# A change to a kernel

A Trainium2 kernel in raw Bass. Each change is traced through the code before it is run; then its result is given, and at the end why.

## The inputs

From the reference program:

~~~python
D_MODEL = 1024
BATCH = 1
SEQ = 256
DEPTH = 2
N_A = DEPTH // 2
N_B = DEPTH - N_A
CONV_WIDTH = 31
N_HEADS = 8
HEAD_DIM = 64
V_DIM = 2 * HEAD_DIM
QK_WIDTH = 2 * N_HEADS * HEAD_DIM
V_WIDTH = N_HEADS * V_DIM
N_BUCKETS = 32
MAX_DISTANCE = 128
Q_BLOCK = 128
N_EXPERTS = 16
N_GROUPS = 4
EXPERTS_PER_GROUP = N_EXPERTS // N_GROUPS
TOP_K = 2
D_EXPERT = 512
ALPHA = (2.0 * DEPTH) ** 0.25
BETA = (8.0 * DEPTH) ** -0.25
LN_EPS = 1e-5
DEPTH_2 = 1
N_META = 16
SSD_HEAD_DIM = 64
SSD_INNER = D_MODEL
SSD_HEADS = SSD_INNER // SSD_HEAD_DIM
SSD_GROUPS = 2
SSD_STATE = 128
SSD_CONV = 4
CHUNK = 128
SB_HEAD_DIM = 64
SB_WIDTH = D_MODEL
SB_HEADS = SB_WIDTH // SB_HEAD_DIM
MIX_WIDTH = SSD_INNER + SB_WIDTH
D_FF = 256 * ((8 * D_MODEL // 3 + 255) // 256)
FFN_CONV = 3
EPS = 1e-6
XBC_WIDTH = SSD_INNER + 2 * SSD_GROUPS * SSD_STATE
OFF_Z = 0
OFF_XBC = OFF_Z + SSD_INNER
OFF_DT = OFF_XBC + XBC_WIDTH
OFF_Q = OFF_DT + SSD_HEADS
OFF_K = OFF_Q + SB_WIDTH
OFF_V = OFF_K + SB_WIDTH
def setup_inputs(seed=0):
    out = dict(first_inputs(seed))
    for name, value in second_inputs(seed + 1).items():
        if name != "x":
            out[name + "_2"] = value
    return out
def setup_inputs(seed=0):
    import zlib
    import numpy as np
    out = dict(_drawn_inputs(seed))
    spreads = {}
    factors = {'b_subln_g': 2.852, 'ssd_conv_b_2': 6.832, 'ffn_conv_b_2': 8.0}
    for name, (base, spread) in spreads.items():
        noise = np.random.default_rng([zlib.crc32(name.encode()), seed]).standard_normal(out[name].shape)
        drawn = base * np.exp(spread * noise) if base else spread * noise
        out[name] = __import__('jax').numpy.asarray(drawn.astype(out[name].dtype))
    for name, factor in factors.items():
        out[name] = (out[name] * factor).astype(out[name].dtype)
    return out
~~~

## The kernel

This version passes the check below. Parts that the changes do not touch are left out, as marked.

~~~python
import math
from contextlib import ExitStack
import numpy as np
import concourse.bass as bass
from concourse import mybir
ARENA = 16640
F32 = mybir.dt.float32
ALU = mybir.AluOpType
ACT = mybir.ActivationFunctionType
AX_X = mybir.AxisListType.X
P = 128
D = 1024
KC = D // P
SEQ = 256
META = 16
L = META + SEQ
DEPTH = 2
ALPHA = (2.0 * DEPTH) ** 0.25
LN_EPS = 1e-5
TAPS = 31
HEADS, HD = 8, 64
N_BUCKETS, MAX_DISTANCE = 32, 128
LAMBDA_INIT = 0.8 - 0.6 * math.exp(-0.3 * 1)
MASKED = -1e30
EXPERTS, GROUPS, PER_GROUP, DE = 16, 4, 4, 512
RING = 6
BANKS = 4
# ... lines 28 to 46 left out
]
VEC_COL = {}
for _tile, _rows in enumerate(VEC_ROWS):
    _at = 0
    for _name, _first, _n in _rows:
        VEC_COL.setdefault(_name, _tile * P + _at)
        _at += _n
# ... lines 54 to 60 stand in the diff
    ("ffn_T", 6), ("up", 2 * FC),
]
def first_jobs():
    at, out = 0, {}
    for name, n in JOBS:
        out[name] = at
        at += n
# ... lines 68 to 84 left out
        self.eng, self.sem, self.n = eng, sem, 0
# ... lines 86 to 89 left out
def program(nc, a, out, stop=None):
    ctx = ExitStack()
    def sb(name, *shape):
        return ctx.enter_context(nc.sbuf_tensor(name, list(shape), F32))
    def sem(name):
        return ctx.enter_context(nc.semaphore(name))
    FJ = first_jobs()
    ring = sb("ring", P, RING, 4096)
    x_nat = sb("x_nat", P, 3, D)
    xT = sb("xT", P, KC, L)
# ... lines 100 to 106 left out
    eps_cols = sb("eps_cols", P, 2)
# ... lines 108 to 114 left out
    small = sb("small", P, 64)
    stats = sb("stats", P, 3, 2, 6)
    arena = sb("arena", P, ARENA)
    psum = ctx.enter_context(nc.psum_tensor("psum", [P, 8, 512], F32))
    rel_scratch = nc.dram_tensor("rel_scratch", (HEADS, 3 * P), F32).ap()
    slot_loaded = [sem(f"slot_loaded{i}") for i in range(RING)]
    job_done = sem("job_done")
    bank_free = [sem(f"bank_free{i}") for i in range(BANKS)]
# ... lines 123 to 128 left out
    var_ready, std_ready = sem("var_ready"), sem("std_ready")
    dve_step, act_step = Chain(nc.vector, sem("dve_step")), Chain(nc.scalar, sem("act_step"))
    pool_step = Chain(nc.gpsimd, sem("pool_step"))
    def carve(at, *shape):
        n = int(np.prod(shape))
        assert at + n <= ARENA, (at, n)
        flat = arena[:, at:at + n]
        if len(shape) == 1:
            return flat
        names = "abcd"[:len(shape)]
        return flat.rearrange(f"p ({' '.join(names)}) -> p {' '.join(names)}", **dict(zip(names, shape)))
# ... lines 140 to 142 left out
    def bank(j):
        return psum[:, j % BANKS, :]
    def take_bank(j):
        if j >= BANKS:
            nc.tensor.wait_ge(bank_free[j % BANKS], j // BANKS)
    def job_ready(eng, j):
        eng.wait_ge(job_done, j + 1)
# ... lines 150 to 152 left out
    def products(dst, pairs):
        for n, (lhsT, rhs) in enumerate(pairs):
            last = nc.tensor.matmul(dst, lhsT, rhs, start=(n == 0), stop=(n == len(pairs) - 1))
        return last
    def columns_of(w, at, n=512):
        return w[:, at:at + n].rearrange("(k p) n -> p k n", p=P)
    units = []
    def add_units(name, srcs, last_jobs):
        first = len(units)
        for s, j in zip(srcs, last_jobs):
            units.append((s, ("job", j)))
        unit_at[name] = first
    unit_at = {}
# ... lines 166 to 168 left out
    add_units("pw2", [columns_of(a["a_w_pw2"][0], c) for c in (0, 512)], [FJ["pw2"] + n for n in (1, 3)])
# ... lines 170 to 175 left out
    def add_moe(layer):
        unit_at[f"moe{layer}"] = len(units)
        for e in range(EXPERTS):
            first = group_first(layer, e // PER_GROUP)
            units.append((("gate", layer, e), ("job", first + IN_GROUP["G", e % PER_GROUP])))
            units.append((("up", layer, e), ("job", first + IN_GROUP["U", e % PER_GROUP])))
# ... lines 182 to 190 stand in the diff
    add_units("w_z", [columns_of(w_in, c) for c in (0, 512)], [FJ["z"] + n for n in (3, 7)])
    add_units("w_xbc", [columns_of(w_in, OFF_XBC + c) for c in (0, 512, 1024)], [FJ["xbc"] + n for n in (3, 7, 11)])
    unit_at["w_sb_q"], unit_at["w_sb_k"] = len(units), len(units) + 2
    for n in range(4):
        units.append((columns_of(w_in, (OFF_Q, OFF_K)[n // 2] + 512 * (n % 2)), ("qk", 4 * n + 4)))
    add_units("w_sb_v", [columns_of(w_in, OFF_V + c) for c in (0, 512)], [FJ["sb_v"] + n for n in (3, 7)])
    add_units("w_out", [columns_of(w_out[part * D:part * D + D], half * 512) for half in range(2) for part in range(2)],
              [FJ["w_out"] + n for n in (3, 3, 7, 7)])
    add_units("w_up", [(columns_of(w_up, 2 * P * n, 2 * P), columns_of(w_up, D_FF + 2 * P * n, 2 * P))
                       for n in range(FC // 2)], [FJ["up"] + 4 * n + 3 for n in range(FC // 2)])
    unit_at["w_down"] = len(units)
# ... lines 202 to 207 left out
    slots, before, landed = [], [], []
    for u in range(len(units)):
        if u < unit_at["w_sb_q"]:
            slots.append(u % RING)
        else:
            others = [s % RING for s in range(unit_at["w_sb_q"], unit_at["w_sb_q"] + RING)
                      if s % RING not in (q_slot, k_slot)]
            slots.append(others[(u - unit_at["w_sb_q"]) % len(others)])
        same = [v for v in range(u) if slots[v] == slots[u]]
        before.append(same[-1] if same else None)
        src = units[u][0]
        dmas = 2 if isinstance(src, tuple) and not isinstance(src[0], str) else 1
        landed.append((landed[same[-1]] if same else 0) + 16 * dmas)
    def slot(u):
        return ring[:, slots[u], :]
    def slot_k(u, n=512):
        return slot(u).rearrange("p (k n) -> p k n", n=n)
    def unit_ready(u):
# ... lines 226 to 231 stand in the diff
        def slot_freed(u, i=0):
            if before[u] is None:
                return
# ... lines 235 to 240 stand in the diff
                sp.wait_ge(down_ready, free[1])
            else:
                sp.wait_ge(down_done[free[1]], free[2] + PER_GROUP * i)
        def load(u, src, dst=None):
            sp.dma_start(slot_k(u) if dst is None else dst, src).then_inc(slot_loaded[slots[u]], 16)
        def load_expert(u, kind, layer, e):
            if kind == "down":
                src = a["moe_w_down"][layer, e if isinstance(e, int) else bass.ds(e, 1)]
                src = src.rearrange("(k p) n -> p k n" if isinstance(e, int) else "a (k p) n -> p (a k) n", p=P)
                load(u, src, slot_k(u, D))
# ... lines 251 to 254 left out
        sp.dma_start(x_nat[:, 1:3, :], a["x"][0].rearrange("(t p) n -> p t n", p=P)).then_inc(x_loaded, 16)
        sp.wait_ge(rows_sent, 1)
# ... lines 257 to 270 left out
        while u < until:
# ... lines 272 to 284 left out
            elif isinstance(src, tuple):
                for side in range(2):
                    sp.dma_start(slot_k(u)[:, :, side * 256:side * 256 + 256], src[side]).then_inc(
# ... lines 288 to 307 left out
    def transposes_pe(first, tiles, src, ready=None):
        j = first
        for t in tiles:
            n = TILE_N[t]
            if ready is not None:
                ready(t)
            for half in range(2):
                take_bank(j)
                for c in range(4):
                    at = (4 * half + c) * P
                    last = nc.tensor.transpose(bank(j)[:, c * P:c * P + n], src(t)[0:n, at:at + P], ident[0:n, 0:n])
                last.then_inc(job_done, 1)
                j += 1
    def transposes_out(first, tiles, dst, gain=None):
        act = nc.scalar
        j = first
        for t in tiles:
            n, at = TILE_N[t], TILE_AT[t]
            for half in range(2):
                job_ready(act, j)
                src = bank(j).rearrange("p (c t) -> p c t", c=4)[:, :, 0:n]
                if gain is None:
                    act.activation(dst[:, 4 * half:4 * half + 4, at:at + n], src, ACT.Copy).then_inc(
                        bank_free[j % BANKS], 1)
                else:
                    for c in range(4):
                        last = act.activation(dst[:, 4 * half + c, at:at + n], src[:, c, :], ACT.Copy,
                                              scale=column(gain, 4 * half + c))
                    last.then_inc(bank_free[j % BANKS], 1)
                j += 1
    def load_norm(k, gain, bias=None):
        act = nc.scalar
        norm_count[k % 2] += 32
        act.dma_start(norm_rows[:, k % 2, 0, :], gain.partition_broadcast(P)).then_inc(norm_loaded[k % 2], 16)
        b = gain if bias is None else bias
        act.dma_start(norm_rows[:, k % 2, 1, :], b.partition_broadcast(P)).then_inc(norm_loaded[k % 2], 16)
    rsqrt_n = [0]
    def next_sqrt():
        rsqrt_n[0] += 1
        return rsqrt_n[0]
    def sqrt_of(act, values, scale, eps, n):
        act.preload_act_table(ACT.Sqrt)
        act.wait_ge(var_ready, n)
        p = values.shape[0]
        bias = eps_cols[0:p, 0:1] if eps == LN_EPS else eps_cols[0:p, 1:2]
        act.activation(values, values, ACT.Sqrt, bias=bias, scale=scale).then_inc(std_ready, 1)
    def reciprocal_of(dve, values, n):
        dve.wait_ge(std_ready, n)
        dve_step(dve.reciprocal(values, values))
    def layer_norm(k, name, normed, last=False):
        mean_var = small[:, 2:6].rearrange("p (t s) -> p t s", s=2)
        root = next_sqrt()
        @block.vector
        def _(dve):
# ... lines 362 to 366 left out
            for t in (1, 2):
                dve_last = dve.bn_aggr(small[:, 2 * t:2 * t + 2], stats[:, t, :, :])
            dve_last.then_inc(var_ready, 1)
            reciprocal_of(dve, mean_var[:, :, 1], root)
            for t in (1, 2):
                dve_step(dve.tensor_scalar(x_nat[:, t, :], x_nat[:, t, :], small[:, 2 * t:2 * t + 1],
                                           small[:, 2 * t + 1:2 * t + 2], ALU.subtract, ALU.mult))
                dve_step(dve.tensor_tensor(x_nat[:, t, :], x_nat[:, t, :], norm_rows[:, k % 2, 0, :], ALU.mult))
                dve.tensor_tensor(x_nat[:, t, :], x_nat[:, t, :], norm_rows[:, k % 2, 1, :], ALU.add).then_inc(
                    normed, 1)
        block.scalar(lambda act: sqrt_of(act, mean_var[:, :, 1], 1.0, LN_EPS, root))
        if last:
            return
        @block.tensor
        def _(pe):
            transposes_pe(FJ[name], (1, 2), lambda t: x_nat[:, t, :], lambda t: pe.wait_ge(normed, t))
        @block.scalar
        def _(act):
            transposes_out(FJ[name], (1, 2), xT)
    def project_natural(first, u0, lhs, tiles, k_chunks, bias=None):
        j = first
        for half in range(2):
            unit_ready(u0 + half)
            for t in tiles:
                n, at = TILE_N[t], TILE_AT[t]
                take_bank(j)
# ... lines 393 to 395 left out
                products(bank(j)[0:n, :], pairs).then_inc(job_done, 1)
                j += 1
    def project_turned(first, parts, turned, tiles=(0, 1, 2)):
        for half in range(2):
            chunks = range(4 * half, 4 * half + 4)
            for i, (*part_units, src, ready) in enumerate(parts):
# ... lines 402 to 404 left out
                for c in chunks:
# ... lines 406 to 412 left out
                    if i == len(parts) - 1:
                        last.then_inc(job_done, 1)
        j = first + KC
        for half in range(2):
            all_read_out(nc.tensor, first + 4 * half + 4)
            for t in tiles:
# ... lines 419 to 423 left out
                last.then_inc(job_done, 1)
                j += 1
    def turned_in(first, turned, function=ACT.Copy):
        for c in range(KC):
            job_ready(nc.scalar, first + c)
            nc.scalar.activation(turned[:, c, :], bank(first + c)[:, 0:L], function).then_inc(
                bank_free[(first + c) % BANKS], 1)
    def add_residual(first, tiles=(1, 2)):
# ... lines 432 to 442 left out
    lam_rows, subln_rows = carve(14628, 4, HD), carve(14884, 2 * HD)
# ... lines 444 to 451 left out
    def constants():
# ... lines 453 to 473 left out
        def _(act):
            act.wait_ge(rows_cleared, 1)
            for tile, parts in enumerate(VEC_ROWS):
                at = 0
                for name, first, n in parts:
                    src = a[name]
                    src = src.rearrange("a b (c p) -> (a b c) p" if len(src.shape) == 3 else "a (c p) -> (a c) p", p=P)
                    act.dma_start(rows[at:at + n, tile, :], src[first:first + n, :]).then_inc(consts_loaded, 16)
# ... lines 482 to 491 left out
            act.dma_start(x_nat[0:META, 0, :], a["meta_tokens_2"]).then_inc(inputs_loaded, 16)
            act.dma_start(lam_rows[:, :, :], a["b_lambda"][0].partition_broadcast(P)).then_inc(inputs_loaded, 16)
            act.dma_start(subln_rows, a["b_subln_g"][0].partition_broadcast(P)).then_inc(inputs_loaded, 16)
# ... lines 495 to 498 left out
            act.activation(vec[:, :], bank(FJ["vec"]), ACT.Copy).then_inc(bank_free[FJ["vec"] % BANKS], 1)
            transposes_out(FJ["conv_xT"], (1, 2), xT)
        @block.tensor
        def _(pe):
# ... lines 503 to 507 left out
            last.then_inc(job_done, 1)
# ... lines 509 to 513 left out
    squares = carve(4500, KC, SEQ)
    sig = carve(6600, 2, SEQ)
    mean_b, rstd_b = carve(7200, SEQ), carve(7500, SEQ)
# ... lines 517 to 523 left out
    def diagonal(eng, n):
# ... lines 525 to 531 left out
        eng.activation(diags[:, n % DIAGS, :], ident[:, :], ACT.Copy,
                       scale=column("a_w_dw", (n % TAPS) * KC + chunk)).then_inc(diag_made, 1)
# ... lines 534 to 536 left out
    def conformer():
        root = next_sqrt()
        @block.tensor
        def _(pe):
            for n in range(KC):
# ... lines 542 to 549 left out
                last.then_inc(job_done, 1)
            pe.wait_ge(inputs_loaded, INPUT_DMAS * 16)
            take_bank(FJ["iota"])
            products(bank(FJ["iota"])[:, 0:P], [(ones[:, :], upto[:, :])]).then_inc(job_done, 1)
            take_bank(FJ["relb"])
            products(bank(FJ["relb"])[0:HEADS, 0:3 * P], [(rel_w[:, :], buckets)]).then_inc(job_done, 1)
            for i, c in enumerate(PE_CHUNKS):
# ... lines 557 to 559 left out
                for tap in range(TAPS):
# ... lines 561 to 564 left out
                    last.then_inc(taps_used if tap < TAPS - 1 else job_done, 1)
# ... lines 566 to 569 left out
            products(bank(j)[:, 0:SEQ], [(ones[:, :], conv[:, c, :]) for c in range(KC)]).then_inc(job_done, 1)
# ... lines 571 to 573 left out
            products(bank(j)[:, 0:SEQ], [(ones[:, :], squares[:, c, :]) for c in range(KC)]).then_inc(job_done, 1)
            pe.wait_ge(act_ready, KC)
            j = FJ["pw2"]
            for half in range(2):
                unit_ready(unit_at["pw2"] + half)
                for t in (0, 1):
# ... lines 580 to 582 left out
                    products(bank(j), pairs).then_inc(job_done, 1)
                    j += 1
        @block.gpsimd
        def _(pool):
            c = POOL_CHUNK
            pool.wait_ge(glu_ready, c + 1)
            for tap in range(TAPS):
                src, w = glu[:, c, tap:tap + SEQ], column("a_w_dw", tap * KC + c)
                if tap == 0:
                    pool.tensor_scalar(conv[:, c, :], src, w, column("a_b_dw", c), ALU.mult, ALU.add).then_inc(
# ... lines 593 to 600 left out
                pool.tensor_tensor(conv[:, c, :], conv[:, c, :], term, ALU.add).then_inc(pool_tap, 1)
        @block.scalar
        def _(act):
            for n in range(DIAGS):
                diagonal(act, n)
            for n in range(KC):
# ... lines 607 to 610 left out
                act.activation(sig[:, n % 2, :], bank(j)[:, SEQ:2 * SEQ], ACT.Sigmoid,
                               bias=column("a_b_pw1", KC + n)).then_inc(sig_ready, 1)
            job_ready(act, FJ["iota"])
            act.activation(counting[:, :], bank(FJ["iota"])[:, 0:P], ACT.Copy).then_inc(
                bank_free[FJ["iota"] % BANKS], 1)
            job_ready(act, FJ["relb"])
            act.activation(by_distance[:, 0:SEQ], bank(FJ["relb"])[0:HEADS, 0:SEQ], ACT.Copy).then_inc(
# ... lines 618 to 620 left out
            def taps_out(i):
                j, c = FJ["conv"] + i, PE_CHUNKS[i]
                job_ready(act, j)
                act.activation(conv[:, c, :], bank(j)[:, 0:SEQ], ACT.Identity, bias=column("a_b_dw", c)).then_inc(
                    bank_free[j % BANKS], 1)
            for n in range(DIAGS, len(PE_CHUNKS) * TAPS):
                if n >= TAPS and n % TAPS == 12:
                    taps_out(n // TAPS - 1)
                diagonal(act, n)
            taps_out(len(PE_CHUNKS) - 1)
            act.wait_ge(rel_written, 16)
            act.wait_ge(centred, 1)
            act.activation(squares[:, :, :], conv[:, :, :], ACT.Square).then_inc(squared, 1)
            sqrt_of(act, rstd_b, 1.0 / D, LN_EPS, root)
            act.wait_ge(conv_normed, 1)
            for c in range(KC):
                act.activation(conv[:, c, :], conv[:, c, :], ACT.Silu, bias=column("a_ln_b", c),
                               scale=column("a_ln_g", c)).then_inc(act_ready, 1)
        @block.vector
        def _(dve):
            dve_step(dve.memset(glu[:, :, 0:PAD], 0.0))
            def gated(n):
                j = FJ["glu"] + n
                dve.wait_ge(sig_ready, n + 1)
                dve.scalar_tensor_tensor(glu[:, n, PAD:PAD + SEQ], bank(j)[:, 0:SEQ], column("a_b_pw1", n),
                                         sig[:, n % 2, :], ALU.add, ALU.mult).then_inc(glu_ready, 1)
# ... lines 647 to 680 left out
            dve.tensor_copy(rstd_b, bank(j)[:, 0:SEQ]).then_inc(var_ready, 1)
# ... lines 682 to 707 left out
    def route(layer):
# ... lines 709 to 717 left out
        def _(dve):
# ... lines 719 to 721 left out
            dve.tensor_tensor(sel, aff, router_b[:, :].unsqueeze(1).broadcast_to([P, 2, EXPERTS]),
                              ALU.add).then_inc(bank_free[J % BANKS], 1)
# ... lines 724 to 727 left out
            first = True
            for hi in range(PER_GROUP):
                for lo in range(hi):
                    dve.tensor_tensor(pair, sg[:, :, :, lo], sg[:, :, :, hi], ALU.add)
                    dve_step(dve.tensor_tensor(cmp, sg[:, :, :, lo], sg[:, :, :, hi], ALU.is_ge))
                    if first:
                        dve.tensor_copy(group_score, pair)
                        first = False
# ... lines 736 to 767 left out
        def _(pe):
# ... lines 769 to 773 left out
            last.then_inc(job_done, 1)
# ... lines 775 to 779 left out
            products(bank(J + 1)[:, 2 * GROUPS:3 * GROUPS],
                     [(ones[:, :], won[:, 0, :]), (ones[:, :], won[:, 1, :])]).then_inc(job_done, 1)
# ... lines 782 to 787 left out
    def overflow(layer):
# ... lines 789 to 797 left out
        def _(pe):
            def body():
                pe.nop().then_inc(w_free, 1)
                with pe.Fori(0, EXPERTS) as i:
# ... lines 802 to 809 left out
                    for n in range(2):
                        pe.wait_ge(w_loaded, i * 48 + 16 * (n + 1))
                        w = over_w.rearrange("p (k n) -> p k n", n=512)
                        products(psum[:, n, :], [(tokens[:, k, :], w[:, k, :]) for k in range(KC)]).then_inc(w_free, 1)
# ... lines 814 to 833 left out
        def _(act):
            def body():
                with act.Fori(0, EXPERTS) as i:
# ... lines 837 to 846 left out
                    act.activation(seatsT[:, 0, :], psum[:, 3, 0:2 * P], ACT.Copy).then_inc(tokens_out, 1)
                    load(1, "moe_w_up", DE)
                    act.activation(silu_g[:, 0, :], psum[:, 0, :], ACT.Silu).then_inc(silu_out, 1)
                    load(2, "moe_w_down", D)
                    act.wait_ge(turned, i + 1)
                    act.activation(hidT[:, 0, :], psum[:, 2, :], ACT.Copy).then_inc(hidT_out, 1)
                    act.wait_ge(w_free, i * 3 + 4)
                    act.activation(over_y.rearrange("p (b n) -> p b n", b=2), psum[:, 4:6, :], ACT.Copy).then_inc(
# ... lines 855 to 857 left out
        def _(dve):
            def body():
                dve.tensor_copy(over_slots.rearrange("p t (g e) -> p t g e", g=GROUPS),
                                slot_of.unsqueeze(3).broadcast_to([P, 2, GROUPS, PER_GROUP]))
                dve.tensor_scalar(over_hi, counting[:, :], float(P), None, ALU.add).then_inc(added, 1)
# ... lines 863 to 882 left out
    def experts(layer):
# ... lines 884 to 893 left out
        def done(eng, j, i=0):
            eng.wait_ge(job_done, j + 1 + i * GROUP_JOBS)
        def read_out(eng, j, i=0):
            eng.wait_ge(bank_free[j % BANKS], j // BANKS + 1 + i * (GROUP_JOBS // BANKS))
        def next_group_jobs(g):
            if g == 0:
                return B, B + 1, B + 2, B + 3
            first = group_first(layer, g - 1)
            return tuple(first + IN_GROUP[x] for x in (("X", 0), ("X", 1), ("R", 0), ("S", 0)))
        @block.vector
        def _(dve):
# ... lines 905 to 926 left out
            with dve.Fori(0, GROUPS - 1) as i:
                dve.wait_ge(job_done, group_first(layer, 0) + i * GROUP_JOBS)
# ... lines 929 to 936 left out
            for t in range(2):
                for half in range(2):
                    job_ready(dve, j)
                    dve.tensor_tensor(x_nat[:, t + 1, half * 512:half * 512 + 512],
                                      base[:, t, half * 512:half * 512 + 512], bank(j), ALU.add).then_inc(
# ... lines 942 to 944 left out
        def _(act):
# ... lines 946 to 949 left out
            def turned(j, e, i):
                done(act, j, i)
                act.activation(hidT[:, e % 2, :], bank(j), ACT.Copy).then_inc(bank_free[j % BANKS], 1)
            def gathered(jobs, g, i=0):
                for half in range(2):
                    j = jobs[half]
                    done(act, j, i)
                    act.activation(tokens[:, 4 * half:4 * half + 4, :], bank(j).rearrange("p (c s) -> p c s", c=4),
                                   ACT.Copy).then_inc(bank_free[j % BANKS], 1)
                j = jobs[3]
                done(act, j, i)
                dst = seatsT[:, g, :] if isinstance(g, int) else seatsT[:, bass.ds(g, 1), :]
                src = bank(j)[:, 0:2 * P] if isinstance(g, int) else bank(j)[:, 0:2 * P].unsqueeze(1)
                act.activation(dst, src, ACT.Copy).then_inc(bank_free[j % BANKS], 1)
            def summed(g):
                act.wait_ge(down_done[layer], g * PER_GROUP + PER_GROUP)
                dst = y_all[:, g, :] if isinstance(g, int) else y_all[:, bass.ds(g, 1), :]
                src = psum[:, SUM[0]:SUM[1] + 1, :].rearrange("p b n -> p (b n)")
                act.activation(dst, src if isinstance(g, int) else src.unsqueeze(1), ACT.Copy).then_inc(sum_free, 1)
# ... lines 969 to 986 left out
        def _(pe):
            def free(j, i=0):
# ... lines 989 to 991 left out
            def fetch(jobs, n, i=0):
                pe.wait_ge(seats_ready, n)
                for half in range(2):
                    free(jobs[half], i)
                    gather(half, bank(jobs[half])).then_inc(job_done, 1)
                free(jobs[2], i)
                products(bank(jobs[2])[:, 0:PER_GROUP], [(seats[:, t, :], gate_cell[:, t, :]) for t in range(2)]
                         ).then_inc(job_done, 1)
# ... lines 1000 to 1002 left out
                last.then_inc(job_done, 1)
            def up_gate(kind, e, i, g=0):
# ... lines 1005 to 1008 left out
                products(bank(j), [(tokens[:, k, :], slot_k(u)[:, k, :]) for k in range(KC)]).then_inc(job_done, 1)
            def turn(j, e, i, g=0):
# ... lines 1011 to 1014 left out
                last.then_inc(job_done, 1)
# ... lines 1016 to 1027 left out
            def group(i, g=0):
                first, second, _, _ = next_group_jobs(g)
# ... lines 1030 to 1052 left out
            for t in range(2):
                for half in range(2):
                    take_bank(j)
                    products(bank(j), [(seatsT[:, n, t * P:t * P + P], y_all[:, n, half * 512:half * 512 + 512])
                                       for n in range(GROUPS)]).then_inc(job_done, 1)
# ... lines 1058 to 1079 left out
    kT, qT = carve(0, KC, SEQ), carve(2048, KC, SEQ)
    v_nat = carve(4096, 2, D)
    bias = carve(6144, HEADS, SEQ)
    o_nat = carve(8192, 2, D)
    oT = carve(10240, KC, L)
    probs, mixed, mixedT = carve(12416, 2, 2, SEQ), carve(13440, 2, SEQ), carve(13952, 2, SEQ)
    neg_lam = small[:, 8:9]
    bias_loaded = sem("bias_loaded")
# ... lines 1088 to 1095 stand in the diff
            for kind, m in (("scores", n), ("turn", n - 1), ("values", n - 2)):
                if 0 <= m < PAIRS:
                    order[kind, m] = FJ["att_heads"] + len(order)
        return order
    AJ = att_jobs()
    @stage
    def attention():
# ... lines 1103 to 1126 stand in the diff
                    pe.matmul(bank(j)[:, comp * SEQ:comp * SEQ + keys], flip, bias[:, h, SEQ - keys:SEQ],
                              start=True, stop=False)
                    last = pe.matmul(bank(j)[:, comp * SEQ:comp * SEQ + keys], qT[rows, c, b * P:b * P + P],
# ... lines 1130 to 1136 stand in the diff
                for kb in range(b + 1):
# ... lines 1138 to 1144 stand in the diff
                products(bank(j)[:, 0:P], [(mixedT[:, n % 2, kb * P:kb * P + P], v_nat[:, kb, h * P:h * P + P])
                                           for kb in range(b + 1)]).then_inc(job_done, 1)
# ... lines 1147 to 1158 stand in the diff
        def _(act):
# ... lines 1160 to 1175 stand in the diff
                    act.wait_ge(mixed_ready, n - 1)
                for comp in range(2):
                    m = 16 + 4 * (n % 2) + comp
                    last = act.activation(probs[:, n % 2, comp, 0:keys], bank(j)[:, comp * SEQ:comp * SEQ + keys],
                                          ACT.Exp, bias=small[:, m:m + 1], accum_out=small[:, m + 2:m + 3])
                last.then_inc(probs_ready, 1)
# ... lines 1182 to 1188 stand in the diff
                    job_ready(act, AJ["values", n - 2])
# ... lines 1190 to 1203 stand in the diff
            pairs = lam_rows[:, :, :].rearrange("p (a b) d -> p a b d", b=2)
            dve_step(dve.tensor_tensor(lam_rows[:, 0:2, :], pairs[:, :, 0, :], pairs[:, :, 1, :], ALU.mult))
            dve.tensor_reduce(small[:, 10:12], lam_rows[:, 0:2, :], AX_X, ALU.add).then_inc(lam_summed, 1)
            for half in range(2):
                for t in range(2):
                    j = FJ["att_v"] + 2 * half + t
                    job_ready(dve, j)
                    dve.tensor_copy(v_nat[:, t, half * 512:half * 512 + 512], bank(j)).then_inc(
                        bank_free[j % BANKS], 1)
            dve.wait_ge(lam_exp, 1)
# ... lines 1214 to 1220 stand in the diff
                src = bank(j).rearrange("p (c k) -> p c k", c=2)[:, :, 0:keys]
# ... lines 1222 to 1228 stand in the diff
                dve_step(dve.tensor_scalar(small[:, m + 1:m + 2], small[:, m + 1:m + 2], neg_lam, None, ALU.mult))
                if n >= 2:
                    job_ready(dve, AJ["turn", n - 2])
                dve_step(dve.tensor_scalar(mixed[:, n % 2, 0:keys], probs[:, n % 2, 0, 0:keys], small[:, m:m + 1],
                                           None, ALU.mult))
                dve.scalar_tensor_tensor(mixed[:, n % 2, 0:keys], probs[:, n % 2, 1, 0:keys],
# ... lines 1235 to 1245 stand in the diff
                    row_max(n)
                if 1 <= n <= PAIRS:
# ... lines 1248 to 1265 stand in the diff
    @stage
    def ffn_norm1():
        layer_norm(3, "ffn1_xT", normed[3], last=True)
    ALL = (0, 1, 2)
    def rms(name, tiles, src, dst, scaled, root):
        lo, hi = 48 + tiles[0], 48 + tiles[-1] + 1
        cleared, summed = sem(f"{name}_cleared"), sem(f"{name}_summed")
        @block.scalar
        def _(act):
            if name in ("ssd_norm", "ffn_post"):
                act.preload_act_table(ACT.Sqrt)
            act.wait_ge(cleared, 1)
            for t in tiles:
                n = TILE_N[t]
                act_last = act.activation(dst(t)[0:n], src(t)[0:n], ACT.Square,
                                          accum_out=small[0:n, 48 + t:49 + t])
            act_last.then_inc(summed, 1)
            act.wait_ge(summed, 1)
            act.activation(small[:, lo:hi], small[:, lo:hi], ACT.Sqrt, bias=eps_cols[:, 1:2],
                           scale=1.0 / D).then_inc(std_ready, 1)
        @block.vector
        def _(dve):
            dve.memset(small[:, lo:hi], 1.0).then_inc(cleared, 1)
# ... lines 1289 to 1293 left out
    def rms_to_T(name, job_name, src, dst, dstT, gain, pe_first=None, act_between=None):
# ... lines 1295 to 1299 left out
        block.tensor(lambda pe: transposes_pe(FJ[job_name], ALL, dst, lambda t: pe.wait_ge(scaled, t + 1)))
# ... lines 1301 to 1325 left out
    def qk_copy(n):
        nc.scalar.wait_ge(qk_done, n + 1)
        dst, scale = (sqT, 0.125) if n < KC else (skT, 1.0)
        nc.scalar.activation(dst[:, n % KC, :], psum[:, BANKS + n % 4, 0:L], ACT.Copy, scale=scale).then_inc(qk_out, 1)
# ... lines 1330 to 1334 left out
    def inner():
        @block.tensor
        def _(pe):
            project_turned(FJ["z"], [(unit_at["w_z"], unit_at["w_z"] + 1, xT, None)], zT)
            for c in range(XC):
# ... lines 1340 to 1342 left out
                products(bank(j)[:, 0:L], [(slot_k(u)[:, k, (c % 4) * P:(c % 4) * P + P], xT[:, k, :])
                                           for k in range(KC)]).then_inc(job_done, 1)
# ... lines 1345 to 1350 left out
            last.then_inc(job_done, 1)
# ... lines 1352 to 1354 left out
        def _(act):
            turned_in(FJ["z"], zT, ACT.Silu)
            j = FJ["z"] + KC
            for half in range(2):
                for t in ALL:
                    n = TILE_N[t]
                    job_ready(act, j)
                    act.activation(zs[0:n, t, half * 512:half * 512 + 512], bank(j)[0:n, :], ACT.Copy).then_inc(
# ... lines 1363 to 1365 left out
            for c in range(XC):
                j = FJ["xbc"] + c
                job_ready(act, j)
                act.activation(xraw[:, c, XPAD:XPAD + L], bank(j)[:, 0:L], ACT.Copy).then_inc(in_ready, 1)
# ... lines 1370 to 1382 left out
        def _(dve):
# ... lines 1384 to 1407 left out
            dve.scalar_tensor_tensor(dt_e, dt_m, -2.0, dt_v, ALU.mult, ALU.add).then_inc(dt_pos, 1)
            dve.wait_ge(dt_exp, 1)
            dve.tensor_scalar(dt_w, dt_e, 1.0, None, ALU.add).then_inc(dt_one, 1)
# ... lines 1411 to 1453 left out
    def ssd():
        @block.tensor
        def _(pe):
            for c in ALL:
# ... lines 1458 to 1462 left out
                products(bank(j)[0:n, SSD_HEADS:2 * SSD_HEADS], [(upto[0:n, 0:n], a_c)]).then_inc(job_done, 1)
# ... lines 1464 to 1468 left out
                last.then_inc(job_done, 1)
                for half in range(2):
# ... lines 1471 to 1475 left out
                    last.then_inc(job_done, 1)
# ... lines 1477 to 1480 left out
                last.then_inc(job_done, 1)
                for q in range(4):
# ... lines 1483 to 1485 left out
                    products(bank(j)[:, 0:4 * n].rearrange("p (h l) -> p h l", h=4),
                             [(ones[0:n, :], steps[0:n, q % 2, :, 0:n])]).then_inc(job_done, 1)
# ... lines 1488 to 1662 left out
    def stick_breaking():
        @block.tensor
        def _(pe):
# ... lines 1666 to 1690 left out
            def values(h):
                dst = sb_values(h)
# ... lines 1693 to 1798 left out
    def project_out():
        root = next_sqrt()
# ... lines 1801 to 1949 left out
~~~

## The check

Each version is built for the chip and then run in the instruction-level simulator with its race detector on. The run must end, and the outputs must be finite and agree with the reference within bounds. A version can fail by a data race, a semaphore race, a deadlock, NaN or inf, wrong values, a read of memory that it has not written, or a refusal by the build. The simulator fills memory that was never written with NaN and refuses most reads of bytes that still belong to an earlier tile.

## Change 1, to the kernel above

~~~diff
--- before.py
+++ after.py
@@ -54,7 +54,7 @@
 JOBS = [
     ("vec", 1), ("conv_xT", 4), ("glu", 8), ("iota", 1), ("relb", 1), ("conv", 2), ("conv_mean", 1), ("conv_var", 1), ("pw2", 4), ("mix0_xT", 4),
     ("route0", 2), ("moe0", 68), ("ffn0_xT", 4),
-    ("att_k", 8), ("att_v", 4), ("att_q", 8), ("att_heads", 3 * 16), ("att_T", 4), ("att_o", 4),
+    ("att_v", 4), ("att_heads", 3 * 16), ("att_T", 4), ("att_o", 4),
     ("mix1_xT", 4), ("route1", 2), ("moe1", 68), ("ffn1_xT", 0),
     ("pre_xT", 6), ("z", 14), ("xbc", XC), ("dt", 1), ("ssd", 3 * 11 + 2 * 2 + 2 * 2), ("y_T", 6),
     ("sb_v", 14), ("sb_heads", 0), ("w_out", 14),
@@ -182,9 +182,10 @@
             units.append((("down", layer, e), ("down", layer, e + 1)))
     add_moe(0)
     w_kv, w_q, w_o = a["w_kv"], a["b_w_q"][0], a["b_w_o"][0]
-    add_units("w_k", [columns_of(w_kv, c) for c in (0, 512)], [FJ["att_k"] + n for n in (3, 7)])
     add_units("w_v", [columns_of(w_kv, c) for c in (D, D + 512)], [FJ["att_v"] + n for n in (1, 3)])
-    add_units("w_q", [columns_of(w_q, c) for c in (0, 512)], [FJ["att_q"] + n for n in (3, 7)])
+    unit_at["w_kq"] = len(units)
+    for n in range(4):
+        units.append((columns_of((w_kv, w_q)[n // 2], 512 * (n % 2)), ("kq", 13 + n)))
     add_units("w_o", [columns_of(w_o, c) for c in (0, 512)], [FJ["att_o"] + n for n in (1, 3)])
     add_moe(1)
     w_in, w_out, w_up, w_down = a["w_in_2"][0], a["w_out_2"][0], a["w_up_2"][0], a["w_down_2"][0]
@@ -226,6 +227,7 @@
         nc.tensor.wait_ge(slot_loaded[slots[u]], landed[u])
     block = ctx.enter_context(nc.Block())
     down_done = [sem("down_done0"), sem("down_done1")]
+    kq_done, kq_out = sem("kq_done"), sem("kq_out")
     qk_done, qk_out, down_ready = sem("qk_done"), sem("qk_out"), sem("down_ready")
     @block.sync
     def _(sp):
@@ -235,6 +237,8 @@
             free = units[before[u]][1]
             if free[0] == "job":
                 sp.wait_ge(job_done, free[1] + 1 + GROUP_JOBS * i)
+            elif free[0] == "kq":
+                sp.wait_ge(kq_done, free[1])
             elif free[0] == "qk":
                 sp.wait_ge(qk_done, free[1])
             elif free[0] == "w_down":
@@ -1088,8 +1092,24 @@
     lam_summed, lam_exp = sem("lam_summed"), sem("lam_exp")
     max_ready, probs_ready, mixed_ready, mixedT_ready, o_ready = (
         sem("max_ready"), sem("probs_ready"), sem("mixed_ready"), sem("mixedT_ready"), sem("o_ready"))
-    o_squared, o_summed, o_normed = sem("o_squared"), sem("o_summed"), sem("o_normed")
+    o_squared, o_normed = sem("o_squared"), sem("o_normed")
+    squares_o = carve(10240, P)
     PAIRS = 2 * HEADS
+    def block_head(n):
+        return n % 2, n // 2
+    def kq_products(p):
+        m, i = p // 4, p % 4
+        unit_ready(unit_at["w_kq"] + i)
+        if p >= 4:
+            nc.tensor.wait_ge(kq_out, p - 3)
+        products(psum[:, BANKS + i, 0:SEQ], [(slot_k(unit_at["w_kq"] + i)[:, k, m * P:m * P + P], xT[:, k, META:L])
+                                             for k in range(KC)]).then_inc(kq_done, 1)
+    def kq_copy(p):
+        m, i = p // 4, p % 4
+        nc.scalar.wait_ge(kq_done, p + 1)
+        dst, scale = (kT, 1.0) if i < 2 else (qT, HD ** -0.5)
+        nc.scalar.activation(dst[:, m + 4 * (i % 2), :], psum[:, BANKS + i, 0:SEQ], ACT.Copy,
+                             scale=scale).then_inc(kq_out, 1)
     def att_jobs():
         order = {}
         for n in range(PAIRS + 2):
@@ -1103,24 +1123,17 @@
         root = next_sqrt()
         @block.tensor
         def _(pe):
-            def channels(first, u0, src):
-                for c in range(KC):
-                    j = first + c
-                    if c % 4 == 0:
-                        unit_ready(u0 + c // 4)
-                    take_bank(j)
-                    products(bank(j)[:, 0:SEQ], [(slot_k(u0 + c // 4)[:, k, (c % 4) * P:(c % 4) * P + P],
-                                                  src[:, k, META:L]) for k in range(KC)]).then_inc(job_done, 1)
-            channels(FJ["att_k"], unit_at["w_k"], xT)
             project_natural(FJ["att_v"], unit_at["w_v"], xT, (1, 2), KC)
-            channels(FJ["att_q"], unit_at["w_q"], xT)
+            for p in range(4):
+                kq_products(p)
             pe.wait_ge(bias_loaded, 16)
             all_read_out(pe, FJ["att_heads"])
             def scores(n):
-                b, h = n // HEADS, n % HEADS
+                b, h = block_head(n)
                 keys = P * (b + 1)
                 j = AJ["scores", n]
                 take_bank(j)
+                pe.wait_ge(kq_out, 4 * (n // 4) + 4)
                 rows = slice(HD * (h % 2), HD * (h % 2) + HD)
                 for comp in range(2):
                     c = 4 * comp + h // 2
@@ -1130,7 +1143,7 @@
                                      kT[rows, c, 0:keys], start=False, stop=True)
                 last.then_inc(job_done, 1)
             def turn(n):
-                b = n // HEADS
+                b, _ = block_head(n)
                 j = AJ["turn", n]
                 take_bank(j)
                 pe.wait_ge(mixed_ready, n + 1)
@@ -1138,7 +1151,7 @@
                     last = pe.transpose(bank(j)[:, kb * P:kb * P + P], mixed[:, n % 2, kb * P:kb * P + P], ident[:, :])
                 last.then_inc(job_done, 1)
             def values(n):
-                b, h = n // HEADS, n % HEADS
+                b, h = block_head(n)
                 j = AJ["values", n]
                 take_bank(j)
                 pe.wait_ge(mixedT_ready, n + 1)
@@ -1147,12 +1160,13 @@
             for n in range(PAIRS + 2):
                 if n < PAIRS:
                     scores(n)
+                if n + 4 < PAIRS:
+                    kq_products(n + 4)
                 if 1 <= n <= PAIRS:
                     turn(n - 1)
                 if n >= 2:
                     values(n - 2)
-            pe.wait_ge(o_normed, 1)
-            transposes_pe(FJ["att_T"], (1, 2), lambda t: o_nat[:, t - 1, :])
+            transposes_pe(FJ["att_T"], (1, 2), lambda t: o_nat[:, t - 1, :], lambda t: pe.wait_ge(o_normed, t))
             all_read_out(pe, FJ["att_o"])
             project_natural(FJ["att_o"], unit_at["w_o"], oT, (1, 2), KC)
         @block.scalar
@@ -1160,16 +1174,12 @@
             act.wait_ge(rel_written, 16)
             skewed = bass.AP(rel_scratch.tensor, 0, [[1, P], [3 * P, HEADS], [1, SEQ]])
             act.dma_start(bias, skewed).then_inc(bias_loaded, 16)
-            for first, dst, scale in ((FJ["att_k"], kT, 1.0), (FJ["att_q"], qT, HD ** -0.5)):
-                for c in range(KC):
-                    j = first + c
-                    job_ready(act, j)
-                    act.activation(dst[:, c, :], bank(j)[:, 0:SEQ], ACT.Copy, scale=scale).then_inc(
-                        bank_free[j % BANKS], 1)
+            for p in range(4):
+                kq_copy(p)
             act.wait_ge(lam_summed, 1)
             act.activation(small[:, 10:12], small[:, 10:12], ACT.Exp).then_inc(lam_exp, 1)
             def exponentials(n):
-                keys = P * (n // HEADS + 1)
+                keys = P * (block_head(n)[0] + 1)
                 j = AJ["scores", n]
                 act.wait_ge(max_ready, n + 1)
                 if n >= 2:
@@ -1182,7 +1192,7 @@
                 act.wait_ge(probs_ready, n + 1)
                 act.nop().then_inc(bank_free[j % BANKS], 1)
             def turned(n):
-                keys = P * (n // HEADS + 1)
+                keys = P * (block_head(n)[0] + 1)
                 j = AJ["turn", n]
                 job_ready(act, j)
                 if n >= 2:
@@ -1190,14 +1200,27 @@
                 act.activation(mixedT[:, n % 2, 0:keys], bank(j)[:, 0:keys], ACT.Copy).then_inc(mixedT_ready, 1)
                 act.wait_ge(mixedT_ready, n + 1)
                 act.nop().then_inc(bank_free[j % BANKS], 1)
-            for n in range(PAIRS + 1):
+            def squares(n):
+                b, h = block_head(n)
+                job_ready(act, AJ["values", n])
+                if n:
+                    act.wait_ge(o_squared, n)
+                col = 32 + HEADS * b + h
+                act.activation(squares_o, bank(AJ["values", n])[:, 0:P], ACT.Square,
+                               accum_out=small[:, col:col + 1]).then_inc(o_squared, 1)
+            for n in range(PAIRS + 2):
                 if n < PAIRS:
                     exponentials(n)
-                if n >= 1:
+                if n + 4 < PAIRS:
+                    kq_copy(n + 4)
+                if 1 <= n <= PAIRS:
                     turned(n - 1)
-            act.wait_ge(o_ready, PAIRS)
-            act.activation(oT_flat, o_nat_flat, ACT.Square).then_inc(o_squared, 1)
-            sqrt_of(act, small[:, 32:48], 1.0 / (2 * HD), LN_EPS, root)
+                if n >= 2:
+                    squares(n - 2)
+            act.preload_act_table(ACT.Sqrt)
+            act.wait_ge(o_squared, PAIRS)
+            act.activation(small[:, 32:48], small[:, 32:48], ACT.Sqrt, bias=eps_cols[:, 0:1],
+                           scale=1.0 / (2 * HD)).then_inc(std_ready, 1)
             transposes_out(FJ["att_T"], (1, 2), oT)
         @block.vector
         def _(dve):
@@ -1214,7 +1237,7 @@
             dve_step(dve.tensor_tensor(neg_lam, small[:, 11:12], small[:, 10:11], ALU.subtract))
             dve_step(dve.tensor_scalar(neg_lam, neg_lam, -LAMBDA_INIT, None, ALU.add))
             def row_max(n):
-                keys = P * (n // HEADS + 1)
+                keys = P * (block_head(n)[0] + 1)
                 j = AJ["scores", n]
                 job_ready(dve, j)
                 m = 16 + 4 * (n % 2)
@@ -1222,7 +1245,7 @@
                 dve_step(dve.tensor_reduce(small[:, m:m + 2], src, AX_X, ALU.max))
                 dve.tensor_scalar(small[:, m:m + 2], small[:, m:m + 2], -1.0, None, ALU.mult).then_inc(max_ready, 1)
             def combine(n):
-                keys = P * (n // HEADS + 1)
+                keys = P * (block_head(n)[0] + 1)
                 m = 16 + 4 * (n % 2) + 2
                 dve.wait_ge(probs_ready, n + 1)
                 dve_step(dve.reciprocal(small[:, m:m + 2], small[:, m:m + 2]))
@@ -1235,11 +1258,13 @@
                                          small[:, m + 1:m + 2], mixed[:, n % 2, 0:keys], ALU.mult,
                                          ALU.add).then_inc(mixed_ready, 1)
             def values_out(n):
-                b, h = n // HEADS, n % HEADS
+                b, h = block_head(n)
                 j = AJ["values", n]
                 job_ready(dve, j)
-                dve.tensor_copy(o_nat[:, b, h * P:h * P + P], bank(j)[:, 0:P]).then_inc(o_ready, 1)
+                dve.scalar_tensor_tensor(o_nat[:, b, h * P:h * P + P], bank(j)[:, 0:P], 1.0 - LAMBDA_INIT,
+                                         subln_rows, ALU.mult, ALU.mult).then_inc(o_ready, 1)
                 dve.wait_ge(o_ready, n + 1)
+                dve.wait_ge(o_squared, n + 1)
                 dve.nop().then_inc(bank_free[j % BANKS], 1)
             for n in range(PAIRS + 2):
                 if n < PAIRS:
@@ -1248,18 +1273,13 @@
                     combine(n - 1)
                 if n >= 2:
                     values_out(n - 2)
-            dve.wait_ge(o_squared, 1)
-            dve.tensor_reduce(small[:, 32:48], oT_flat.rearrange("p (h d) -> p h d", d=P), AX_X,
-                              ALU.add).then_inc(var_ready, 1)
             reciprocal_of(dve, small[:, 32:48], root)
-            heads_of = o_nat_flat.rearrange("p (h d) -> p h d", d=P)
-            dve_step(dve.tensor_tensor(heads_of, heads_of, small[:, 32:48].unsqueeze(2).broadcast_to([P, 16, P]),
-                                       ALU.mult))
-            dve.scalar_tensor_tensor(heads_of, heads_of, 1.0 - LAMBDA_INIT,
-                                     subln_rows.unsqueeze(1).broadcast_to([P, 16, P]), ALU.mult,
-                                     ALU.mult).then_inc(o_normed, 1)
+            for b in range(2):
+                heads_of = o_nat[:, b, :].rearrange("p (h d) -> p h d", d=P)
+                rms = small[:, 32 + HEADS * b:32 + HEADS * b + HEADS]
+                dve.tensor_tensor(heads_of, heads_of, rms.unsqueeze(2).broadcast_to([P, HEADS, P]),
+                                  ALU.mult).then_inc(o_normed, 1)
             add_residual(FJ["att_o"])
-    o_nat_flat, oT_flat = arena[:, 8192:10240], arena[:, 10240:12288]
     @stage
     def mix_norm1():
         layer_norm(2, "mix1_xT", normed[2])
~~~

### Trace

1. The diff, in order.
   - JOBS drops `att_k` and `att_q`, 16 jobs.
   - Units: `w_k` and `w_q` become four `w_kq` units freed by `("kq", 13 + n)`.
   - New semaphores `kq_done` and `kq_out`, and an SP branch for "kq".
   - `o_summed` is dropped, `squares_o` is carved at 10240, and `block_head`, `kq_products` and `kq_copy` are added on PSUM banks 4 to 7.
   - PE: `channels` is removed, and `scores` waits on `kq_out`. The pair order changes, and `transposes_pe` waits on `o_normed` per tile.
   - ACT: `kq_copy`, per-pair `squares` into `small[:, 32:48]`, and an inlined Sqrt in place of `sqrt_of`.
   - DVE: `values_out` applies the gain and waits on `o_squared`. The tail loses its wait, its reduce and a `var_ready` increment.

2. Job numbers. Sixteen fewer jobs is 0 mod BANKS = 4, so each later job keeps its bank. The remaining stages compute their waits from FJ, so their counts shift consistently. This closes.

3. Units and slots. Two, two and two units became two and four, so later unit numbers stay the same. If `w_v` is u, then `w_kq` is u+2 to u+5 and `w_o` is u+6 and u+7, which reuse the `w_v` slots freed by the `att_v` jobs. Unit i of `w_kq` is last read at p = 12+i, where `kq_done` reaches 13+i. That matches `13 + n`. `landed` is recomputed by its loop. Nothing is overwritten early.

4. Is each k and q chunk ready for its scores? p = 4m+i writes chunk `m + 4 * (i % 2)`, to kT for i < 2 and to qT otherwise.
   - Pair 0 (b 0, h 0) reads chunks 0 and 4. These come from p = 0..3, and the wait is `kq_out` >= 4.
   - Pair 7 (b 1, h 3) reads chunks 1 and 5, with a wait of 8.
   - Pair 15 (h 7) reads chunks 3 and 7, with a wait of 16.
   
   The last `kq_products` is p = 15 at n = 11, before `scores(12)`. Every reader is covered.

5. Banks 4 to 7. For p >= 4, `nc.tensor.wait_ge(kq_out, p - 3)` requires copy p-4, which is the previous reader of that bank. The earlier MoE sums in those banks feed x_nat, then the norm, then xT, which PE needs before this stage. The wait for 16 in `scores(12)` precedes the next MoE writes. This use is ordered.

6. Does the pair loop lock up? For 2 <= n < PAIRS the job offsets are scores 3n-3, turn 3n-2 and values 3n-1. `scores(n)` therefore takes the bank of values n-4. DVE frees that in iteration n-2, after `o_squared` >= n-3, and ACT makes that increment in its own iteration n-2. In iteration n, ACT needs `max_ready` n+1 and the turn of n-1. DVE supplies `row_max(n)` and `combine(n-1)` before its new wait in `values_out(n-2)`. Trips n = 0 and 1 skip values. Trip n = 17 has only values 15, and `o_squared` reaches 16. The loop drains.

7. `squares_o` covers arena 10240 to 10367, inside oT. ACT alone writes it, and each repeat waits for the previous `o_squared`. The oT writes come after `wait_ge(o_squared, PAIRS)`. The accumulator columns are 32+8b+h, 16 distinct ones, all written before Sqrt. ACT may read PSUM and write fp32 SBUF, so the operands are legal.

8. Are the two reads of the values bank ordered? ACT reads `bank(AJ["values", n])[:, 0:P]` after `job_ready`. DVE reads the same columns after its own `job_ready`, and no wait separates these two reads. DVE waits on `o_squared` only after its read. The Trainium skill, on the PSUM page, states that ScalarE and VectorE reads of one bank and quadrant at the same time raise a collision on the chip. Both are reads, so no bytes change. Whether the simulator's detector counts read against read is not shown. This remains a possible fault, dependent on timing and on the detector.

9. Values of the normalisation. Squares are taken of the raw PSUM values. DVE stores value × 0.2-type constant × gain, and the later multiply by the reciprocal root commutes with both. Per-tile `o_normed` counts 1 and 2 match `t` in (1, 2). The first `values_out` reads `subln_rows`, loaded in `constants`, and PE has waited for all the `INPUT_DMAS`; DVE follows its PE jobs. The constant is really `1.0 - LAMBDA_INIT`, the same as before. The result is algebraically unchanged.

10. The removed tail and the semaphores it carried. Removed on DVE: `dve.wait_ge(o_squared, 1)` and the reduce ending `ALU.add).then_inc(var_ready, 1)`. Removed on ACT: `sqrt_of(act, small[:, 32:48], ...)`, which held `act.wait_ge(var_ready, n)`. In their place ACT waits on `o_squared` and increments only `std_ready`. The stage still has `root = next_sqrt()`, and DVE still calls `reciprocal_of(dve, small[:, 32:48], root)`. Does any later wait count that missing increment?

11. Counting roots in stage order: let attention's root be r. Earlier users are the conformer, with `dve.tensor_copy(rstd_b, ...).then_inc(var_ready, 1)`, and the layer norms, with `dve_last.then_inc(var_ready, 1)`. Each makes one increment per root, so `var_ready` is r-1 on entry to attention. `std_ready` reaches r in attention and its own reciprocal proceeds. `var_ready` leaves at r-1, where the old code left r.

12. Next is `mix_norm1`, `layer_norm(2, "mix1_xT", normed[2])`. Its `root = next_sqrt()` gives r+1. DVE runs bn_aggr and raises `var_ready` from r-1 to r, then sits in `reciprocal_of` at `dve.wait_ge(std_ready, r + 1)`. ACT runs `sqrt_of` with `act.wait_ge(var_ready, r + 1)`, sees r, and cannot issue the Sqrt that would increment `std_ready`. Could another increment arrive? The next printed one is in `ffn_norm1`, also on DVE and behind the blocked wait. The `rms` stages increment only `std_ready` in their printed Sqrt, and come later still. With r = 4 (conformer, two norms, attention) ACT wants 5 and gets 4. PE waits on `normed[2]`, and all progress stops.

13. Weighing. The lost `var_ready` increment stops the run in `mix_norm1` on every schedule. The unordered ACT and DVE reads of the values bank would come earlier but harm only if read pairs are reported. The forecast is a hang, with ACT waiting on `var_ready` and DVE on `std_ready`.

Verdict before the run: it deadlocks (chance of passing: 3 in 100).

### Result

The version failed with a data race.

~~~text
PsumBankConflict: PSUM bank conflict (core 0): Activation READ(psum) and the earlier DVE READ(psum) both use PSUM bank 2, partitions 0-31, and nothing orders them: the earlier instruction is DVE instruction #324 and engine Activation is only synchronized with DVE instructions through #323.
Prior Instruction I-3454 : DVE TensorScalarPtr wait:S[job_done]>=111 out=[dt.float32@arena_set+8192:[[16640, 128], [1, 128]]] in=[dt.float32@psum_set+1024:[[4096, 128], [1, 128]], 0.6444909324090307, dt.float32@arena_set+14884:[[16640, 128], [1, 128]]] op0=AluOpType.mult reverse0=False op1=AluOpType.mult reverse1=False apply_transpose=False is_tensor_scalar_addr=False is_scalar_tensor_tensor=True is_tensor_tensor_scan=False negate_second_output=False  update:S[o_ready]++1
Current Instruction I-3184 : ACT Activation wait:S[job_done]>=111 out=[dt.float32@arena_set+10240:[[16640, 128], [1, 128]], dt.float32@small_set+32:[[64, 128], [1, 1]]] in=[dt.float32@psum_set+1024:[[4096, 128], [1, 128]], 0, 1, 0] func=ActivationFunctionType.Square  update:S[o_squared]++1
~~~

## Trying a fix

Step 8 found this: the DVE instruction and the Activation Square both read bank 2 after `job_done` 111, pair 0, and DVE waits on `o_squared` too late. That wait must precede DVE's read. Steps 10 to 12 name the lost `var_ready` increment, which DVE must also supply.

~~~diff
--- before.py
+++ after.py
@@ -1262,8 +1262,8 @@
                 j = AJ["values", n]
                 job_ready(dve, j)
+                dve.wait_ge(o_squared, n + 1)
                 dve.scalar_tensor_tensor(o_nat[:, b, h * P:h * P + P], bank(j)[:, 0:P], 1.0 - LAMBDA_INIT,
                                          subln_rows, ALU.mult, ALU.mult).then_inc(o_ready, 1)
                 dve.wait_ge(o_ready, n + 1)
-                dve.wait_ge(o_squared, n + 1)
                 dve.nop().then_inc(bank_free[j % BANKS], 1)
             for n in range(PAIRS + 2):
@@ -1274,4 +1274,5 @@
                 if n >= 2:
                     values_out(n - 2)
+            dve.nop().then_inc(var_ready, 1)
             reciprocal_of(dve, small[:, 32:48], root)
             for b in range(2):
~~~

Each DVE read of a values bank now follows the completed Square of that pair, and the bank is still released only after both reads. ACT's iteration n needs nothing from `values_out(n - 2)`, so the moved wait adds no cycle. The DVE nop restores one `var_ready` increment per root, after the previous root's `std_ready` wait, so `mix_norm1` gets its count. The remaining risk is a fault in later code that the early stop hid. Chance of passing: 88 in 100.

The patched version passed the check.

The run confirms that the patched version passes in the simulator; it was not run on a chip. The moved wait cures the collision. It gives up an overlap of two reads that may not overlap. A wait in ACT's `squares` on `o_ready` would order them the other way. The restored `var_ready` increment follows from the code, but no run showed the hang or tested that hunk alone.

## Why change 1 failed

The rule is in the message, and the Trainium skill's PSUM page agrees: two engines on one bank and quadrant at once collide, ScalarE read against VectorE read included. When the reads overlap on a chip, that page gives status 1004 and mostly wrong data. No chip run of this kernel is shown.

Before the change, DVE alone read the values bank. ACT squared `o_nat_flat` in SBUF after `act.wait_ge(o_ready, PAIRS)`.

The trace in hindsight. Step 8 found the exact pair and then discounted it: "Both are reads, so no bytes change". The contents of the bank do not change, but that does not make the pair harmless: the PSUM page it cited says that colliding readers mostly get wrong data. Step 8 also called the fault dependent on timing. Whether the reads overlap on a chip is, but the missing order that the message reports is not, since no wait ordered the reads on any schedule. Step 13 granted that these reads come before `mix_norm1`, but said that they harm only if read pairs are reported, and so forecast the hang.

The hang of steps 10 to 12 follows from the printed code, provided that the left-out lines make no further increment of `var_ready`: `next_sqrt()` advances the root while attention no longer increments `var_ready`. No run showed it, because the conflict came first.

Step 9's "0.2-type constant" is also wrong: `1.0 - LAMBDA_INIT` is 0.6445.

To carry over. When a change gives a quadrant of a PSUM bank a second reader on another engine, check that one of the two reads waits for the other, directly or through a chain of waits; a wait of both on the matmul's `job_done` does not order them. On ScalarE and VectorE, two unordered reads of the same bank and quadrant are already a conflict.
